# A change to a kernel

A Trainium2 kernel in raw Bass. Each change is traced through the code before it is run; then its result is given, and at the end why.

## The inputs

From the reference program:

~~~python
D_MODEL = 1024
BATCH = 1
SEQ = 512
DEPTH = 2
RET_HEADS = 4
RET_QK_DIM = 128
RET_V_DIM = 256
RET_QK_W = RET_HEADS * RET_QK_DIM
RET_V_W = RET_HEADS * RET_V_DIM
RET_CHUNK = 128
ROPE_BASE = 10000.0
POOL_WINDOWS = (2, 4, 8, 16)
POOL_GROUPS = 4
POOL_GROUP_DIM = D_MODEL // 8
POOL_W = POOL_GROUPS * POOL_GROUP_DIM
N_BRANCH = 2
IN_W = 2 * RET_QK_W + 2 * RET_V_W + POOL_W + N_BRANCH * D_MODEL
IN_SPLITS = (RET_QK_W, 2 * RET_QK_W, 2 * RET_QK_W + RET_V_W, 2 * RET_QK_W + 2 * RET_V_W,
             2 * RET_QK_W + 2 * RET_V_W + POOL_W, 2 * RET_QK_W + 2 * RET_V_W + POOL_W + D_MODEL)
N_EXPERTS = 16
N_GROUPS = 4
EXPERTS_PER_GROUP = N_EXPERTS // N_GROUPS
TOP_K = 2
D_EXPERT = D_MODEL // 2
MOE_BLOCK = 256
EPS = 1e-6
kernel_name = "hybrid_retention_pool_grouped_moe_adaln"
_drawn_inputs = setup_inputs
def setup_inputs(seed: int = 0) -> dict:
    key = jax.random.key(seed)
    ks = jax.random.split(key, 20)
    f32 = jnp.float32
    nrm = lambda k, shape, sc: jax.random.normal(k, shape, f32) * sc
    return {
        "x": nrm(ks[0], (BATCH, SEQ, D_MODEL), 1.0),
        "c": nrm(ks[1], (BATCH, D_MODEL), 1.0),
        "w_ada": nrm(ks[2], (DEPTH, D_MODEL, 6 * D_MODEL), 0.5 * D_MODEL ** -0.5),
        "b_ada": nrm(ks[3], (DEPTH, 6 * D_MODEL), 0.02),
        "norm1_g": 1.0 + nrm(ks[4], (DEPTH, D_MODEL), 0.02),
        "norm2_g": 1.0 + nrm(ks[5], (DEPTH, D_MODEL), 0.02),
        "w_in": nrm(ks[6], (DEPTH, D_MODEL, IN_W), D_MODEL ** -0.5),
        "w_ret_o": nrm(ks[7], (DEPTH, RET_V_W, D_MODEL), RET_V_W ** -0.5),
        "pool_w": nrm(ks[8], (DEPTH, POOL_GROUPS, POOL_GROUP_DIM, POOL_GROUP_DIM), POOL_GROUP_DIM ** -0.5),
        "pool_scale": 1.0 + nrm(ks[9], (DEPTH, POOL_W), 0.1),
        "w_pool_o": nrm(ks[10], (DEPTH, POOL_W, D_MODEL), POOL_W ** -0.5),
        "w_out": nrm(ks[11], (DEPTH, D_MODEL, D_MODEL), D_MODEL ** -0.5),
        "w_router": nrm(ks[12], (D_MODEL, N_EXPERTS), D_MODEL ** -0.5),
        "b_router": nrm(ks[13], (N_EXPERTS,), 0.01),
        "w_e_gate": nrm(ks[14], (DEPTH, N_EXPERTS, D_MODEL, D_EXPERT), D_MODEL ** -0.5),
        "w_e_up": nrm(ks[15], (DEPTH, N_EXPERTS, D_MODEL, D_EXPERT), D_MODEL ** -0.5),
        "w_e_down": nrm(ks[16], (DEPTH, N_EXPERTS, D_EXPERT, D_MODEL), D_EXPERT ** -0.5),
        "final_g": 1.0 + nrm(ks[17], (D_MODEL,), 0.02),
    }
def setup_inputs(seed=0):
    import zlib
    import numpy as np
    out = dict(_drawn_inputs(seed))
    spreads = {}
    factors = {}
    for name, (base, spread) in spreads.items():
        noise = np.random.default_rng([zlib.crc32(name.encode()), seed]).standard_normal(out[name].shape)
        drawn = base * np.exp(spread * noise) if base else spread * noise
        out[name] = __import__('jax').numpy.asarray(drawn.astype(out[name].dtype))
    for name, factor in factors.items():
        out[name] = (out[name] * factor).astype(out[name].dtype)
    return out
~~~

## The kernel

This version passes the check below. Parts that the changes do not touch are left out, as marked.

~~~python
from contextlib import ExitStack
import numpy as np
import concourse.bass as bass
from concourse import mybir
F32 = mybir.dt.float32
F32R = mybir.dt.float32r
I32 = mybir.dt.int32
ALU = mybir.AluOpType
ACT = mybir.ActivationFunctionType
AX = mybir.AxisListType.X
P = 128
D = 1024
T = 512
DEPTH = 2
NT = T // P
HEADS = 4
DK = 128
DV = 256
WINDOWS = (2, 4, 8, 16)
NE = 16
NG = 4
EPS = 1e-6
CAP = 128
LEVELS = T // CAP
NOV = 2 * T // CAP - 1
NSLOT = (NE + NOV) * CAP
GROUPS = [("q", 4), ("k", 4), ("v0", 4), ("v1", 4), ("u", 4), ("g0", 4), ("g1", 4), ("ap0", 4), ("P0", 2),
# ... lines 28 to 33 left out
MIX = sum(n for _, n in GROUPS)
EXP = 12
PROD = MIX + EXP * NE
NADA = 12
ADA_PIECES = 4
RAW_SLOTS = 8
W_SLOTS = 4
PRE = 4 * ADA_PIECES
RAW_MIX = MIX + NADA * ADA_PIECES
# ... lines 43 to 53 left out
STREAM = layer_stream()
RAW_OF_W = {s[1]: r for r, s in enumerate(STREAM) if s[0] == "w"}
# ... lines 56 to 112 left out
def build(nc, w, x_in, c_in, consts, rotary, ada_rows, pool_w, pool_scale, final_g, out):
# ... lines 114 to 116 left out
    y_rows = nc.dram_tensor("y_rows", (NSLOT, D), F32, kind="Internal").ap()
    with ExitStack() as ctx:
        def sem(name):
            return ctx.enter_context(nc.semaphore(name))
        at = (nc.sbuf_base + 63) // 64 * 64
# ... lines 122 to 125 left out
        def sb(name, shape, dtype, offset):
            return nc.alloc_sbuf_tensor_at(name, shape, dtype, offset=offset)
# ... lines 128 to 130 left out
        hT_hi = sb("hT_hi", [P, 8, T], F32R, region(16))
        hT_lo = sb("hT_lo", [P, 8, T], F32R, region(16))
        A = region(32)
# ... lines 134 to 138 left out
        yT_lo = sb("yT_lo", [P, 8, T], F32R, A + 16384)
        xg = sb("xg", [P, 2, D], F32, A)
        xgT_hi = sb("xgT_hi", [P, 2, D], F32R, A + 8192)
        xgT_lo = sb("xgT_lo", [P, 2, D], F32R, A + 16384)
# ... lines 143 to 149 stand in the diff
        o_w = sb("o_w", [P, 1024], F32, A + 12288)
        o_sig = sb("o_sig", [P, 2, 256], F32, A + 16384)
        o_hid = sb("o_hid", [P, 512], F32, A + 18432)
        o_hidT = sb("o_hidT", [P, 4, P], F32, A + 20480)
        hot = sb("hot", [P, 2, NT, P], F32, A + 24576)
        B = region(16)
        y = sb("y", [P, NT, D], F32, B)
# ... lines 157 to 162 stand in the diff
        rope = sb("rope", [P, 2, NT, DK], F32, C)
        u = sb("u", [P, NT, 512], F32, C)
        mixT = sb("mixT", [P, 4, T], F32, C + 8192)
# ... lines 166 to 171 left out
        h_nat = sb("h_nat", [P, 2, D], F32, Dr)
        sig_ret = sb("sig_ret", [P, NT, 512], F32, Dr)
        shift_row = sb("shift_row", [P, D], F32, region(4))
        scale_row = sb("scale_row", [P, D], F32, region(4))
        gate_row = sb("gate_row", [P, D], F32, region(4))
# ... lines 177 to 179 left out
        tmp = sb("tmp", [P, 2, 512], F32, region(4))
        const = sb("const", [P, NCONST], F32, region((NCONST * 4 + 1023) // 1024))
# ... lines 182 to 188 stand in the diff
            return sb(name, [P, n], F32, router_at - (n * 4 + 63) // 64 * 64)
        pscale = small("pscale", 4)
        cond = small("cond", 8)
        cond_raw = small("cond_raw", 8)
        wr_hi = small("wr_hi", 8 * NE, F32R)
        wr_lo = small("wr_lo", 8 * NE, F32R)
        y_ss = small("y_ss", 16)
        y_std = small("y_std", 16)
        y_rs = small("y_rs", 16)
# ... lines 198 to 203 stand in the diff
        s4b = router_small("s4b", 16)
        rt = router_small("rt", 64)
        pairs = router_small("pairs", 96)
        r1 = router_small("r1", 4)
        top = router_small("top", 8)
        wts = small("wts", 8)
# ... lines 210 to 213 left out
        ovn = router_small("ovn", 16)
# ... lines 215 to 222 left out
        ov_base = small("ov_base", 1)
        slot_i = small("slot_i", 8, I32)
        idx = small("idx", 16, I32)
        ov_range = small("ov_range", 2, I32)
# ... lines 227 to 233 stand in the diff
        ps = ctx.enter_context(nc.psum_tensor("ps", [P, 8, 512], F32))
        ident = k("ident")
# ... lines 236 to 238 left out
        w_used = sem("w_used")
# ... lines 240 to 243 left out
        unit_free = sem("unit_free")
# ... lines 245 to 249 left out
        x_std_ready = sem("x_std_ready")
        h_ready = sem("h_ready")
# ... lines 252 to 263 left out
        x_added = sem("x_added")
        x_final = sem("x_final")
        ada_mac = sem("ada_mac")
        ada_sum = sem("ada_sum")
        ada_row_ready = sem("ada_row_ready")
        ada_add_landed = sem("ada_add_landed")
        mod_stored = [sem(f"mod_stored{i}") for i in range(2)]
        x_saved = sem("x_saved")
        x_back = sem("x_back")
        rope_landed = sem("rope_landed")
        pw_landed = sem("pw_landed")
# ... lines 275 to 280 stand in the diff
        chosen_ready = sem("chosen_ready")
        pos_ready = sem("pos_ready")
        hot_ready = sem("hot_ready")
        idx_sum = sem("idx_sum")
        idx_ready = sem("idx_ready")
# ... lines 286 to 290 left out
        hid_ready = sem("hid_ready")
        hidT_ready = sem("hidT_ready")
# ... lines 293 to 300 stand in the diff
        ov_y = sem("ov_y")
        norm_done = sem("norm_done")
# ... lines 303 to 314 left out
        def unit_value(l, name, n):
            return l * NUNIT + (UNIT0[name] + n + 1)
        OV_STEPS = 22
        FILLS = 16 * -(-NOV * CAP // T)
        def apart(eng):
            eng.sem_inc(steps, 1)
# ... lines 321 to 327 left out
        def overflow_blocks(eng, l):
            apart(eng)
            start = eng.value_load(ov_range[0:1, 0:1], min_val=0, max_val=DEPTH * NOV)
            count = eng.value_load(ov_range[0:1, 1:2], min_val=0, max_val=NOV)
            return start, count
# ... lines 333 to 339 stand in the diff
            act.activation(cond[:], cond_raw[:], ACT.Sigmoid).then_inc(cond_sig, 1)
            def hi(l, q, r):
# ... lines 342 to 352 stand in the diff
                act.activation(dst, ps[:, bank].rearrange("p (a b) -> p a b", a=4) if len(dst.shape) == 3 else ps[:, bank],
                               ACT.Copy, scale=scale).then_inc(unit_hi, 1)
            def transposed_hi(l, name, dst, tiles, quads):
                n = 0
                for t in tiles:
                    for j in quads:
                        unit_hi_half(l, name, n, dst[:, 4 * j:4 * j + 4, t * P:(t + 1) * P])
                        n += 1
            def retention_head(l, h):
                for n in range(3):
                    i = 3 * h + n
                    act.wait_ge(kv_used, l * 12 + (i + 1 + 2))
                    act.activation(state[:, n], kv_sum[:, n], ACT.Copy, scale=GAMMA_C[h]).then_inc(state_ready, 1)
                for n in range(NT):
                    act.wait_ge(y_read, l * 16 + (4 * h + n + 1 + 2))
                    act.activation(y_sq[:], y[:, n, h * DV:(h + 1) * DV], ACT.Square,
                                   accum_out=y_ss[:, 4 * h + n:4 * h + n + 1])
# ... lines 370 to 373 left out
            def head_deviations(l, pair):
                act.activation(y_std[:, 8 * pair:8 * pair + 8], y_ss[:, 8 * pair:8 * pair + 8], ACT.Sqrt,
                               bias=k("eps"), scale=1.0 / DV).then_inc(y_std_ready, 1)
# ... lines 377 to 381 left out
            def read_group(l, g):
                name = NAMES[g]
                for t in range(NT):
                    if name in ("v0", "v1"):
                        half = int(name[1])
# ... lines 387 to 424 left out
            def expert(l, e, odd, last):
                E = l * NE + e
                q0 = l * PROD + e * EXP
# ... lines 428 to 436 left out
                def hidT(half):
                    act.wait_ge(hidT_ready, E * 2 + (half + 1))
                    act.activation(hidT_hi[:, 256 * half:256 * half + 256], ps[:, 6 + half, 0:256],
                                   ACT.Copy).then_inc(hidT_hi_ready, 1)
# ... lines 441 to 452 left out
                if not last:
                    hi_e(12)
                    hi_e(13)
# ... lines 456 to 476 stand in the diff
                        if LAST[NAMES[g]] == q:
                            read_group(l, g)
# ... lines 479 to 489 stand in the diff
                apart(act)
                with act.Fori(0, NE // 2 - 1) as j:
                    expert(l, j * 2, 0, False)
# ... lines 493 to 499 stand in the diff
                    with act.Fori(0, count) as slot:
                        b = slot + before
                        act.wait_ge(ov_step, b * OV_STEPS + 13)
                        for half in range(2):
# ... lines 504 to 518 stand in the diff
            v.sem_inc(y_read, 2)
            v.sem_inc(gated, 2)
# ... lines 521 to 528 left out
            v.sem_inc(x_final, NT)
            def lo(l, q, r):
                v.wait_ge(w_hi_ready, l * PROD + (q + 1))
                v.tensor_tensor(w_lo[:, q % W_SLOTS], raw[:, r % RAW_SLOTS], w_hi[:, q % W_SLOTS],
                                ALU.subtract).then_inc(raw_used, 1)
# ... lines 534 to 547 left out
            def ada_finish(a_all, scale):
# ... lines 549 to 554 left out
                one.then_inc(ada_row_ready, 1)
            for a in range(4):
# ... lines 557 to 559 left out
                             4 * a)
# ... lines 561 to 576 stand in the diff
                    if t >= 1:
                        for j in range(2):
                            unit_lo_half(l, name, 2 * (t - 1) + j, hT_hi, hT_lo, t - 1, j)
                for j in range(2):
                    unit_lo_half(l, name, 2 * (NT - 1) + j, hT_hi, hT_lo, NT - 1, j)
            def unit_lo_half(l, name, n, dst_hi, dst_lo, t, j):
# ... lines 583 to 585 left out
                v.tensor_tensor(dst_lo[where], ps[:, bank].rearrange("p (a b) -> p a b", a=4), dst_hi[where],
                                ALU.subtract).then_inc(unit_free, 1)
            def acc_wait(l, g, t):
                if t < 3:
                    v.wait_ge(acc_ready, l * (3 * NGROUP) + (3 * g + t + 1))
                else:
                    v.wait_ge(w_used, w_done(l, LAST[NAMES[g]]))
# ... lines 593 to 719 left out
            def route_tokens(l):
                lg3 = lg[:].rearrange("p (t e) -> p t e", e=NE)
# ... lines 722 to 733 left out
                def tt(dst, a, b, op):
                    one = v.tensor_tensor(dst, a, b, op)
                    v.drain()
                    return one
                def first_largest(dst3, src3, biggest, n, rev):
                    tt(dst3, src3, wide(biggest, n), ALU.is_equal)
                    tt(dst3, dst3, rev.unsqueeze(1).broadcast_to([P, NT, n]), ALU.mult)
                    v.tensor_reduce(r1[:], dst3, AX, ALU.max)
# ... lines 742 to 748 stand in the diff
                v.tensor_tensor(lg3, lg3, wide(r1[:]), ALU.subtract).then_inc(max_off, 1)
                v.wait_ge(exp_done, l + 1)
                v.tensor_reduce(r1[:], pr3, AX, ALU.add)
# ... lines 752 to 776 left out
                v.tensor_tensor(chosen[:], hot1[:], hot2[:], ALU.add).then_inc(chosen_ready, 1)
# ... lines 778 to 781 left out
                v.tensor_tensor(wts[:, 0:4], top[:, 0:4], r1[:], ALU.mult)
                v.tensor_tensor(wts[:, 4:8], top[:, 4:8], r1[:], ALU.mult)
# ... lines 784 to 796 stand in the diff
                    v.drain()
                for j in range(2):
# ... lines 799 to 804 stand in the diff
                v.drain()
# ... lines 806 to 830 left out
                tt(rt3, rt3, k("ecap").unsqueeze(1).broadcast_to([P, NT, NE]), ALU.add)
                tt(pos3, rt3, pos3, ALU.add)
                for j in range(2):
# ... lines 834 to 844 stand in the diff
                    cols = slice(512 * j, 512 * j + 512)
                    v.tensor_tensor(xgT_lo[:, slot, cols], ps[:, 4 + j], xgT_hi[:, slot, cols],
                                    ALU.subtract).then_inc(xgT_lo_ready, 1)
            def expert(l, e, odd, last):
                E = l * NE + e
                q0 = l * PROD + e * EXP
                def lo_e(n):
                    r = 12 * odd + n
                    v.wait_ge(w_hi_ready, q0 + (MIX + n + 1))
                    v.tensor_tensor(w_lo[:, n % W_SLOTS], raw[:, r % RAW_SLOTS], w_hi[:, n % W_SLOTS],
                                    ALU.subtract).then_inc(raw_used, 1)
                def hidden(half):
                    v.wait_ge(act_sig, E * 2 + (half + 1))
# ... lines 858 to 860 left out
                    v.tensor_tensor(hid[:, 256 * half:256 * half + 256], s, ps[:, half, 256:512],
                                    ALU.mult).then_inc(hid_ready, 1)
                def hidT(half):
                    v.wait_ge(hidT_hi_ready, E * 2 + (half + 1))
                    cols = slice(256 * half, 256 * half + 256)
# ... lines 866 to 879 left out
                if not last:
                    lo_e(12)
                    lo_e(13)
# ... lines 883 to 892 stand in the diff
                        if LAST[NAMES[g]] == q:
                            read_group(l, g)
                            misc(l, NAMES[g])
# ... lines 896 to 906 stand in the diff
                    expert(l, j * 2 + 1, 1, False)
                expert(l, NE - 2, 0, False)
                expert(l, NE - 1, 1, True)
                before, count = overflow_blocks(v, l)
                with v.If(count > 0):
                    v.wait_ge(w_used, l * PROD + (PROD + W_SLOTS))
                    apart(v)
                    with v.Fori(0, count) as slot:
# ... lines 915 to 920 left out
                        v.tensor_scalar(ov_base[:], ov_base[:], float(CAP), None, ALU.add).then_inc(ov_step, 1)
                        v.wait_ge(ov_step, b * OV_STEPS + 2)
                        v.tensor_copy(o_idx[:], ps[:, 6, 0:1]).then_inc(ov_step, 1)
                        v.wait_ge(ov_step, b * OV_STEPS + 4)
                        v.tensor_copy(o_xT[:, 0:4], ps[:, 4].rearrange("p (a b) -> p a b", a=4))
                        v.tensor_copy(o_xT[:, 4:8], ps[:, 5].rearrange("p (a b) -> p a b", a=4)).then_inc(ov_step, 1)
                        v.wait_ge(ov_step, b * OV_STEPS + 14)
# ... lines 928 to 930 left out
                        for half in range(2):
                            one = v.tensor_tensor(o_hid[:, 256 * half:256 * half + 256], o_sig[:, half],
                                                  ps[:, half, 256:512], ALU.mult)
                        one.then_inc(ov_step, 1)
# ... lines 935 to 959 stand in the diff
        def _(pe):
            pe.sem_inc(w_used, W_SLOTS)
            pe.sem_inc(xgT_ready, 2)
            pe.wait_ge(consts_landed, 16)
            def three_passes(dst, a_hi, a_lo, b_hi, b_lo, start, stop):
                pe.matmul(dst, a_lo, b_hi, start=start, stop=False)
                pe.matmul(dst, a_hi, b_lo, start=False, stop=False)
                return pe.matmul(dst, a_hi, b_hi, start=False, stop=stop)
            def group(l, g):
# ... lines 969 to 974 left out
                for j in range(n):
# ... lines 976 to 978 left out
                    for t in range(NT):
                        if j == 0:
                            pe.wait_ge(acc_free, l * (4 * NGROUP) + (4 * g + t + 1))
                        for i in range(2):
                            cols = slice(t * P, (t + 1) * P)
                            w_cols = slice(512 * i, 512 * i + 512)
                            mm = three_passes(ps[:, t], left_hi[:, 2 * j + i, cols], left_lo[:, 2 * j + i, cols],
                                              w_hi[:, s, w_cols], w_lo[:, s, w_cols],
                                              j == 0 and i == 0, j == n - 1 and i == 1)
                        if j == n - 1 and t < 3:
                            mm.then_inc(acc_ready, 1)
                    mm.then_inc(w_used, 1)
            def unit(l, name, n):
                pe.wait_ge(unit_free, l * NUNIT + (UNIT0[name] + n + 1))
                return ps[:, 4 + (UNIT0[name] + n) % 2]
            def units_done(l, name):
                n = UNITS[name]
                pe.wait_ge(unit_free, l * NUNIT + (UNIT0[name] + n + 2))
            def transposes(l, name, n, src):
                bank = unit(l, name, n)
# ... lines 999 to 1010 stand in the diff
                        cols = slice(n * P, (n + 1) * P)
                        one = pe.matmul(ps[:, 4 + h % 2, cols], kT[:, h, cols], qT[:, h, cols], start=True, stop=True)
# ... lines 1013 to 1099 left out
            def expert(l, e, odd, last):
                E = l * NE + e
                q0 = l * PROD + e * EXP
# ... lines 1103 to 1105 left out
                def gate_up(n):
                    half, j = n // 4, n % 4
# ... lines 1108 to 1110 left out
                    for i in range(2):
                        a = slice((2 * j + i) * P, (2 * j + i + 1) * P)
                        b = slice(512 * i, 512 * i + 512)
                        mm = three_passes(ps[:, half], xgT_hi[:, odd, a], xgT_lo[:, odd, a], w_hi[:, n % W_SLOTS, b],
                                          w_lo[:, n % W_SLOTS, b], j == 0 and i == 0, j == 3 and i == 1)
                    mm.then_inc(w_used, 1)
                def down(n):
# ... lines 1118 to 1123 left out
                    for i in range(2):
                        a = slice(j * P, (j + 1) * P)
                        b = slice(512 * i, 512 * i + 512)
                        mm = three_passes(ps[:, 2 + i], hidT_hi[:, a], hidT_lo[:, a], w_hi[:, n % W_SLOTS, b],
                                          w_lo[:, n % W_SLOTS, b], j == 0, j == 3)
                    mm.then_inc(w_used, 1)
                def hidden_transposes(half):
                    pe.wait_ge(hid_ready, E * 2 + (half + 1))
# ... lines 1132 to 1146 left out
                down(11)
            for a in range(4):
# ... lines 1149 to 1171 stand in the diff
                                  chosen[:, NE * s:NE * s + NE], start=s == 0, stop=s == t)
                for s in range(NT):
# ... lines 1174 to 1180 left out
                one.then_inc(idx_sum, 1)
                pe.wait_ge(acc_free, acc_value(l, NGROUP - 1, NT - 1))
                gathered_transposes(l * NE, 0)
                apart(pe)
                with pe.Fori(0, NE // 2 - 1) as j:
                    expert(l, j * 2, 0, False)
# ... lines 1187 to 1192 stand in the diff
                    apart(pe)
                    with pe.Fori(0, count) as slot:
                        b = slot + before
                        pe.wait_ge(ov_step, b * OV_STEPS + 1)
                        for n in range(8):
                            one = pe.matmul(ps[:, 6, 0:1], o_hot[:, n], k("tokid")[:, n % NT:n % NT + 1], start=n == 0, stop=n == 7)
                        one.then_inc(ov_step, 1)
                        pe.wait_ge(ov_x, b * 16 + 16)
                        pe.wait_ge(ov_step, b * OV_STEPS + 3)
                        for i in range(8):
                            one = pe.transpose(ps[:, 4 + i // 4, (i % 4) * P:(i % 4 + 1) * P], o_x[:, i * P:(i + 1) * P], ident)
                        one.then_inc(ov_step, 1)
                        pe.wait_ge(ov_step, b * OV_STEPS + 5)
                        for n in range(EXP):
                            if n == 8:
                                pe.wait_ge(ov_step, b * OV_STEPS + 15)
# ... lines 1209 to 1213 left out
                            for i in range(2):
                                piece = o_w[:, 512 * i:512 * i + 512]
                                if n < 8:
                                    mm = pe.matmul(ps[:, n // 4], o_xT[:, 2 * (n % 4) + i], piece,
                                                   start=n % 4 == 0 and i == 0, stop=n % 4 == 3 and i == 1)
                                else:
                                    mm = pe.matmul(ps[:, 2 + i], o_hidT[:, n - 8], piece, start=n == 8, stop=n == 11)
# ... lines 1221 to 1223 left out
        def _(pool):
# ... lines 1225 to 1233 left out
            for a in range(4):
                if a:
                    pool.wait_ge(ada_row_ready, a)
# ... lines 1237 to 1239 left out
            def broadcast_rows(dst, first, semaphore):
                src = mod[bass.ds(first, 2)].rearrange("a n -> (a n)").unsqueeze(0).broadcast_to([P, D])
                pool.dma_start(dst[:], src).then_inc(semaphore, 16)
            def expert(l, e, odd, last):
                E = l * NE + e
                if not last:
# ... lines 1246 to 1249 left out
                    pool.indirect_dma_start(xg[:, 1 - odd], None, h_rows,
                                            bass.IndirectOffsetOnAxis(ap=idx_next[:, 1 - odd:2 - odd], axis=0)
                                            ).then_inc(gathered[1 - odd], 16)
                pool.wait_ge(y_copied, E + 2)
# ... lines 1254 to 1266 stand in the diff
                pool.wait_ge(h_ready, l * 8 + 4)
                pool.wait_ge(x_saved, l * 16 + 16)
                apart(pool)
# ... lines 1270 to 1275 left out
                for a in range(NADA):
                    a_all = l * NADA + (4 + a)
                    pool.wait_ge(ada_row_ready, a_all)
# ... lines 1279 to 1281 left out
                    if a == 1:
                        for p in range(2):
                            pool.wait_ge(mod_stored[p], l * 96 + 48)
                        apart(pool)
                        broadcast_rows(gate_row, l * NADA + 4, gate_landed)
                    if a == 5:
                        for p in range(2):
                            pool.wait_ge(mod_stored[p], l * 96 + 80)
# ... lines 1290 to 1295 left out
                pool.wait_ge(x_added, l * 8 + 8)
                for p in range(2):
                    pool.wait_ge(mod_stored[p], l * 96 + 96)
                apart(pool)
                broadcast_rows(gate_row, l * NADA + 10, gate_landed)
                for t in range(NT):
# ... lines 1302 to 1307 stand in the diff
                apart(pool)
                pool.indirect_dma_start(xg[:, 0], None, h_rows, bass.IndirectOffsetOnAxis(ap=idx[:, 0:1], axis=0)
# ... lines 1310 to 1315 left out
                expert(l, NE - 1, 1, True)
                for p in range(2):
# ... lines 1318 to 1323 stand in the diff
                    with pool.Fori(0, count) as slot:
                        b = slot + before
                        e = pool.value_load(ov_expert[0:1, bass.ds(slot, 1)], min_val=0, max_val=NE - 1)
                        pool.wait_ge(ov_step, b * OV_STEPS + 3)
# ... lines 1328 to 1330 left out
                        for n in range(EXP):
                            pool.wait_ge(ov_step, b * OV_STEPS + (5 + n if n < 8 else 17 + n - 8))
# ... lines 1333 to 1335 left out
                        pool.wait_ge(ov_step, b * OV_STEPS + OV_STEPS)
                        apart(pool)
                        pool.dma_start(y_rows[bass.ds(slot * CAP + NE * CAP, CAP)], o_y[0:CAP]).then_inc(ov_y, 16)
                        pool.wait_ge(ov_y, b * 16 + 16)
# ... lines 1340 to 1352 stand in the diff
                apart(pool)
                pool.dma_start(out[t * P:(t + 1) * P], x[:, t]).then_inc(out_stored, 16)
            pool.wait_ge(out_stored, 16 * NT)
            for p in range(2):
                pool.wait_ge(mod_stored[p], 8 * (4 + DEPTH * NADA))
def weight_stream(w_ada, w_in, w_ret_o, w_pool_o, w_out, w_gate, w_up, w_down):
# ... lines 1359 to 1367 left out
    for l in range(DEPTH):
# ... lines 1369 to 1380 left out
        for e in range(NE):
            for half in range(2):
                cols = slice(256 * half, 256 * half + 256)
# ... lines 1384 to 1433 left out
~~~

## The check

Each version is built for the chip and then run in the instruction-level simulator with its race detector on. The run must end, and the outputs must be finite and agree with the reference within bounds. A version can fail by a data race, a semaphore race, a deadlock, NaN or inf, wrong values, a read of memory that it has not written, or a refusal by the build. The simulator fills memory that was never written with NaN and refuses most reads of bytes that still belong to an earlier tile.

## Change 1, to the kernel above

~~~diff
--- before.py
+++ after.py
@@ -143,7 +143,7 @@
         hid = sb("hid", [P, 512], F32, A + 24576)
         hidT_hi = sb("hidT_hi", [P, 512], F32R, A + 26624)
         hidT_lo = sb("hidT_lo", [P, 512], F32R, A + 28672)
-        y_pair = sb("y_pair", [P, 2, 2, D], F32, A)
+        y_pair = sb("y_pair", [P, NT, 2, D], F32, A)
         o_hot = sb("o_hot", [P, 8, P], F32, A)
         o_x = sb("o_x", [P, D], F32, A + 4096)
         o_xT = sb("o_xT", [P, 8, P], F32, A + 8192)
@@ -157,6 +157,7 @@
         ypT_hi = sb("ypT_hi", [P, 4, T], F32R, B)
         ypT_lo = sb("ypT_lo", [P, 4, T], F32R, B + 8192)
         y_out = sb("y_out", [P, 2, D], F32, B)
+        squares = sb("squares", [P, D], F32, B)
         o_y = sb("o_y", [P, D], F32, B + 8192)
         C = region(16)
         x = sb("x", [P, NT, D], F32, C)
@@ -182,7 +183,7 @@
         pw = sb("pw", [P, 4, P], F32, region(2))
         def small(name, n, dtype=F32):
             return sb(name, [P, n], dtype, region(((n * 4 + 63) // 64) * 64 / 1024))
-        router_at = A + 8192
+        router_at = B + 8192
         def router_small(name, n):
             nonlocal router_at
             router_at += (n * 4 + 63) // 64 * 64
@@ -198,6 +199,7 @@
         x_ss = small("x_ss", 4)
         x_std = small("x_std", 4)
         x_rs = small("x_rs", 4)
+        lgT = router_small("lgT", T)
         lg = router_small("lg", 64)
         probs = router_small("probs", 64)
         s4 = router_small("s4", 16)
@@ -227,7 +229,7 @@
         ov_expert = small("ov_expert", NOV, I32)
         o_idx = small("o_idx", 1, I32)
         idx_next = small("idx_next", 2, I32)
-        assert at <= 229344, at
+        assert at <= 229344 and router_at <= B + 16384
         def k(name):
             o, n = CONST_AT[name]
             return const[:, o:o + n]
@@ -275,6 +277,8 @@
         norm_rows = sem("norm_rows")
         gate_landed = sem("gate_landed")
         row_stored = [sem(f"row_stored{i}") for i in range(2)]
+        logitsT_ready = sem("logitsT_ready")
+        logitsT_copied = sem("logitsT_copied")
         logits_ready = sem("logits_ready")
         max_off = sem("max_off")
         exp_done = sem("exp_done")
@@ -293,8 +297,8 @@
         hidT_hi_ready = sem("hidT_hi_ready")
         hidT_lo_ready = sem("hidT_lo_ready")
         y_copied = sem("y_copied")
-        pair_in = [[sem(f"pair_in{i}{j}") for j in range(2)] for i in range(2)]
-        pair_scaled = sem("pair_scaled")
+        slots_ready = sem("slots_ready")
+        pair_in = [sem(f"pair_in{i}") for i in range(NT)]
         ov_step = sem("ov_step")
         ov_w = sem("ov_w")
         ov_x = sem("ov_x")
@@ -333,7 +337,6 @@
         @block.scalar
         def _(act):
             act.sem_inc(state_ready, 3)
-            act.sem_inc(y_copied, 1)
             act.wait_ge(consts_landed, 16)
             act.activation(wr_hi[:], k("wr"), ACT.Copy).then_inc(wr_hi_ready, 1)
             act.wait_ge(c_landed, 16)
@@ -342,11 +345,11 @@
                 act.wait_ge(landed[r % RAW_SLOTS], land_value(l, r))
                 act.wait_ge(w_used, l * PROD + (q + 1))
                 act.activation(w_hi[:, q % W_SLOTS], raw[:, r % RAW_SLOTS], ACT.Copy).then_inc(w_hi_ready, 1)
-            def row_deviations(l, which):
-                for t in range(NT):
-                    act.activation(h_nat[:, t % 2], x[:, t], ACT.Square, accum_out=x_ss[:, t:t + 1])
-                    act.drain()
-                act.activation(x_std[:], x_ss[:], ACT.Sqrt, bias=k("eps"), scale=1.0 / D).then_inc(x_std_ready, 1)
+            def row_deviations(t):
+                act.activation(squares[:], x[:, t], ACT.Square, accum_out=x_ss[:, t:t + 1])
+                act.drain()
+                act.activation(x_std[:, t:t + 1], x_ss[:, t:t + 1], ACT.Sqrt, bias=k("eps"),
+                               scale=1.0 / D).then_inc(x_std_ready, 1)
             def unit_hi_half(l, name, n, dst, scale=1.0):
                 act.wait_ge(unit_ready, unit_value(l, name, n))
                 bank = 4 + (UNIT0[name] + n) % 2
@@ -456,21 +459,17 @@
                     gathered_hi(E + 1, 1 - odd)
                     hi_e(14)
                     hi_e(15)
-                act.wait_ge(w_used, q0 + (MIX + EXP + W_SLOTS))
-                act.wait_ge(row_stored[odd], l * 160 + (e - odd) * 8 + 32)
-                for half in range(2):
-                    one = act.activation(y_out[:, odd, 512 * half:512 * half + 512], ps[:, 2 + half], ACT.Copy)
-                one.then_inc(y_copied, 1)
             def gathered_hi(E, slot):
                 for j in range(2):
                     act.wait_ge(xgT_ready, E * 2 + (j + 1 + 2))
                     act.activation(xgT_hi[:, slot, 512 * j:512 * j + 512], ps[:, 4 + j], ACT.Copy).then_inc(xgT_hi_ready, 1)
+            for q in range(W_SLOTS):
+                hi(0, q, RAW_OF_W[q])
             apart(act)
             with act.Fori(0, DEPTH) as l:
-                for q in range(W_SLOTS):
-                    hi(l, q, RAW_OF_W[q])
-                act.wait_ge(x_final, l * NT + NT)
-                row_deviations(l, 0)
+                for t in range(NT):
+                    act.wait_ge(x_final, l * NT + (t + 1))
+                    row_deviations(t)
                 transposed_hi(l, "h1", hT_hi, range(NT), range(2))
                 for q in range(MIX):
                     for g in range(NGROUP):
@@ -479,11 +478,14 @@
                             misc(l, NAMES[g])
                     if q + W_SLOTS < MIX:
                         hi(l, q + W_SLOTS, RAW_OF_W[q + W_SLOTS])
+                for t in range(NT):
+                    act.wait_ge(x_added, l * 8 + (4 + t + 1))
+                    row_deviations(t)
+                transposed_hi(l, "h2", hT_hi, range(NT), range(2))
+                act.wait_ge(logitsT_ready, l + 1)
+                act.activation(lgT[0:NE], ps[0:NE, 6], ACT.Copy).then_inc(logitsT_copied, 1)
                 for q in range(W_SLOTS):
                     hi(l, MIX + q, RAW_MIX + q)
-                act.wait_ge(x_added, l * 8 + 8)
-                row_deviations(l, 1)
-                transposed_hi(l, "h2", hT_hi, range(NT), range(2))
                 act.wait_ge(max_off, l + 1)
                 act.activation(probs[:], lg[:], ACT.Exp).then_inc(exp_done, 1)
                 gathered_hi(l * NE, 0)
@@ -493,7 +495,7 @@
                     expert(l, j * 2 + 1, 1, False)
                 expert(l, NE - 2, 0, False)
                 expert(l, NE - 1, 1, True)
-                act.wait_ge(idx_ready, l + 1)
+                act.wait_ge(slots_ready, l + 1)
                 before, count = overflow_blocks(act, l)
                 with act.If(count > 0):
                     apart(act)
@@ -504,15 +506,17 @@
                             one = act.activation(o_sig[:, half], ps[:, half, 0:256], ACT.Sigmoid)
                         one.then_inc(ov_step, 1)
                 act.nop()
-                for t in range(NT):
-                    act.wait_ge(pair_in[t % 2][0], l * 32 + 16 * (t // 2 + 1))
-                    act.activation(y_pair[:, t % 2, 0], y_pair[:, t % 2, 0], ACT.Copy,
-                                   scale=wts[:, t:t + 1]).then_inc(pair_scaled, 1)
-            act.wait_ge(x_final, DEPTH * NT + NT)
-            row_deviations(0, 0)
+                with act.If(l < DEPTH - 1):
+                    for q in range(W_SLOTS):
+                        hi(l + 1, q, RAW_OF_W[q])
+                act.nop()
+            for t in range(NT):
+                act.wait_ge(x_final, DEPTH * NT + (t + 1))
+                row_deviations(t)
         @block.vector
         def _(v):
             v.sem_inc(raw_used, RAW_SLOTS)
+            v.sem_inc(y_copied, 1)
             v.sem_inc(acc_free, 4)
             v.sem_inc(unit_free, 2)
             v.sem_inc(kv_used, 2)
@@ -561,16 +565,18 @@
                 if a:
                     v.wait_ge(mod_stored[(a - 1) % 2], 16 * ((a - 1) // 2 + 1))
                 ada_finish(a, a >= 2)
+            def inverse_deviation(before, t):
+                v.wait_ge(x_std_ready, before + (t + 1))
+                v.reciprocal(x_rs[:, t:t + 1], x_std[:, t:t + 1])
+                v.drain()
             def modulated_norm(l, which, name):
-                v.wait_ge(x_std_ready, l * 2 + (which + 1))
-                v.reciprocal(x_rs[:], x_std[:])
-                v.drain()
                 v.wait_ge(norm_rows, l * 64 + 32 * (which + 1))
                 for t in range(NT):
                     if t >= 2:
                         v.wait_ge(unit_ready, unit_value(l, name, 2 * (t - 2) + 1))
                         if which == 1:
                             v.wait_ge(row_stored[t % 2], l * 160 + 16)
+                    inverse_deviation(l * 8 + 4 * which, t)
                     v.scalar_tensor_tensor(h_nat[:, t % 2], x[:, t], x_rs[:, t:t + 1], scale_row[:], ALU.mult, ALU.mult)
                     v.drain()
                     v.tensor_tensor(h_nat[:, t % 2], h_nat[:, t % 2], shift_row[:], ALU.add).then_inc(h_ready, 1)
@@ -742,7 +748,7 @@
                     v.drain()
                     tt(dst3, dst3, wide(r1[:], n), ALU.is_equal)
                 v.wait_ge(logits_ready, l + 1)
-                tt(lg3, ps[:, 6, 0:64].rearrange("p (t e) -> p t e", e=NE),
+                tt(lg3, ps[:, 7, 0:64].rearrange("p (t e) -> p t e", e=NE),
                    k("br").unsqueeze(1).broadcast_to([P, NT, NE]), ALU.add)
                 v.tensor_reduce(r1[:], lg3, AX, ALU.max)
                 v.drain()
@@ -784,13 +790,11 @@
                 for j in range(2):
                     v.tensor_tensor(hotid[:, 64 * j:64 * j + 64].rearrange("p (t e) -> p t e", e=NE), hots[j],
                                     wide(k("tokid")), ALU.mult)
+                for q in range(W_SLOTS):
+                    lo(l, MIX + q, RAW_MIX + q)
                 v.wait_ge(pos_ready, l + 1)
                 v.tensor_copy(pos[:], ps[:, 7, 0:64])
-                v.tensor_scalar(ovn[:], ps[:, 7, 64:80], float(CAP), None, ALU.is_gt)
-                v.drain()
-                for level in range(2, LEVELS):
-                    v.scalar_tensor_tensor(ovn[:], ps[:, 7, 64:80], float(level * CAP), ovn[:], ALU.is_gt, ALU.add)
-                    v.drain()
+                v.drain()
                 for j in range(2):
                     tt(rt3, hots[j], pos3, ALU.mult)
                     v.tensor_reduce(posk[:, 4 * j:4 * j + 4], rt3, AX, ALU.add)
@@ -799,6 +803,13 @@
                     for t in range(NT):
                         one = v.tensor_scalar(hot[:, j, t], k("iota"), posk[:, 4 * j + t:4 * j + t + 1], None, ALU.is_equal)
                 one.then_inc(hot_ready, 1)
+                v.wait_ge(idx_sum, l + 1)
+                v.tensor_copy(idx[:], ps[:, 6, 64:80]).then_inc(idx_ready, 1)
+                v.tensor_scalar(ovn[:], ps[:, 7, 64:80], float(CAP), None, ALU.is_gt)
+                v.drain()
+                for level in range(2, LEVELS):
+                    v.scalar_tensor_tensor(ovn[:], ps[:, 7, 64:80], float(level * CAP), ovn[:], ALU.is_gt, ALU.add)
+                    v.drain()
                 v.memset(ovc[:, 0:16], 0.0)
                 v.memset(ovd[:, 0:16], 0.0)
                 v.tensor_copy(ovc[:, 16:32], ovn[:])
@@ -834,11 +845,10 @@
                     tt(rt3, hots[j], pos3, ALU.mult)
                     v.tensor_reduce(slotf[:, 4 * j:4 * j + 4], rt3, AX, ALU.add)
                     v.drain()
+                v.memset(ov_base[:], float(NE * CAP))
                 v.tensor_copy(slot_i[:], slotf[:])
-                v.memset(ov_base[:], float(NE * CAP))
-                v.drain()
-                v.wait_ge(idx_sum, l + 1)
-                v.tensor_copy(idx[:], ps[:, 6, 64:80]).then_inc(idx_ready, 1)
+                v.drain()
+                v.sem_inc(slots_ready, 1)
             def gathered_lo(E, slot):
                 for j in range(2):
                     v.wait_ge(xgT_hi_ready, E * 2 + (j + 1))
@@ -883,10 +893,16 @@
                     gathered_lo(E + 1, 1 - odd)
                     lo_e(14)
                     lo_e(15)
+                v.wait_ge(w_used, q0 + (MIX + EXP + W_SLOTS))
+                v.wait_ge(row_stored[odd], l * 160 + (e - odd) * 8 + 32)
+                for half in range(2):
+                    cols = slice(512 * half, 512 * half + 512)
+                    one = v.tensor_tensor(y_out[:, odd, cols], ps[:, 2 + half], gate_row[:, cols], ALU.mult)
+                one.then_inc(y_copied, 1)
+            for q in range(W_SLOTS):
+                lo(0, q, RAW_OF_W[q])
             apart(v)
             with v.Fori(0, DEPTH) as l:
-                for q in range(W_SLOTS):
-                    lo(l, q, RAW_OF_W[q])
                 modulated_norm(l, 0, "h1")
                 for q in range(MIX):
                     for g in range(NGROUP):
@@ -896,11 +912,10 @@
                             ada_step(l, g)
                     if q + W_SLOTS < MIX:
                         lo(l, q + W_SLOTS, RAW_OF_W[q + W_SLOTS])
-                for q in range(W_SLOTS):
-                    lo(l, MIX + q, RAW_MIX + q)
                 modulated_norm(l, 1, "h2")
                 route_tokens(l)
                 gathered_lo(l * NE, 0)
+                v.wait_ge(gate_landed, l * 32 + 32)
                 apart(v)
                 with v.Fori(0, NE // 2 - 1) as j:
                     expert(l, j * 2, 0, False)
@@ -935,25 +950,23 @@
                         v.wait_ge(ov_step, b * OV_STEPS + 16)
                         v.tensor_copy(o_hidT[:], ps[:, 6].rearrange("p (a b) -> p a b", a=4)).then_inc(ov_step, 1)
                         v.wait_ge(ov_step, b * OV_STEPS + 21)
-                        v.tensor_copy(o_y[:, 0:512], ps[:, 2])
-                        v.tensor_copy(o_y[:, 512:1024], ps[:, 3]).then_inc(ov_step, 1)
+                        v.tensor_tensor(o_y[:, 0:512], ps[:, 2], gate_row[:, 0:512], ALU.mult)
+                        v.tensor_tensor(o_y[:, 512:1024], ps[:, 3], gate_row[:, 512:1024], ALU.mult).then_inc(ov_step, 1)
                         v.drain()
                 v.nop()
-                v.wait_ge(gate_landed, l * 32 + 32)
+                with v.If(l < DEPTH - 1):
+                    for q in range(W_SLOTS):
+                        lo(l + 1, q, RAW_OF_W[q])
+                v.nop()
                 for t in range(NT):
-                    v.wait_ge(pair_in[t % 2][1], l * 32 + 16 * (t // 2 + 1))
-                    v.wait_ge(pair_scaled, l * NT + (t + 1))
-                    s = y_pair[:, t % 2, 0]
-                    v.scalar_tensor_tensor(s, y_pair[:, t % 2, 1], wts[:, 4 + t:5 + t], s, ALU.mult, ALU.add)
+                    v.wait_ge(pair_in[t], l * 32 + 32)
+                    v.scalar_tensor_tensor(x[:, t], y_pair[:, t, 0], wts[:, t:t + 1], x[:, t], ALU.mult, ALU.add)
                     v.drain()
-                    v.tensor_tensor(s, s, gate_row[:], ALU.mult)
-                    v.drain()
-                    v.tensor_tensor(x[:, t], x[:, t], s, ALU.add).then_inc(x_final, 1)
-            v.wait_ge(x_std_ready, DEPTH * 2 + 1)
-            v.reciprocal(x_rs[:], x_std[:])
-            v.drain()
-            v.wait_ge(norm_rows, DEPTH * 64 + 16)
+                    v.scalar_tensor_tensor(x[:, t], y_pair[:, t, 1], wts[:, 4 + t:5 + t], x[:, t], ALU.mult,
+                                           ALU.add).then_inc(x_final, 1)
+            v.wait_ge(norm_rows, DEPTH * 64 + 48)
             for t in range(NT):
+                inverse_deviation(DEPTH * 8, t)
                 v.scalar_tensor_tensor(x[:, t], x[:, t], x_rs[:, t:t + 1], scale_row[:], ALU.mult,
                                        ALU.mult).then_inc(norm_done, 1)
         @block.tensor
@@ -999,12 +1012,10 @@
                 for i in range(4):
                     one = pe.transpose(bank[:, i * P:(i + 1) * P], src[:, i * P:(i + 1) * P], ident)
                 one.then_inc(unit_ready, 1)
-            def norm_transposes(l, which, name):
-                for t in range(NT):
-                    pe.wait_ge(h_ready, l * 8 + (4 * which + t + 1))
-                    for j in range(2):
-                        transposes(l, name, 2 * t + j, h_nat[:, t % 2, 512 * j:512 * j + 512])
-                units_done(l, name)
+            def norm_transposes(l, which, name, t):
+                pe.wait_ge(h_ready, l * 8 + (4 * which + t + 1))
+                for j in range(2):
+                    transposes(l, name, 2 * t + j, h_nat[:, t % 2, 512 * j:512 * j + 512])
             def retention_pair(l, h0):
                 def score(h):
                     for n in range(NT):
@@ -1149,23 +1160,32 @@
                 ada_reduce(a)
             apart(pe)
             with pe.Fori(0, DEPTH) as l:
-                norm_transposes(l, 0, "h1")
+                for t in range(NT):
+                    norm_transposes(l, 0, "h1", t)
+                units_done(l, "h1")
                 pe.wait_ge(y_copied, l * NE + 1)
                 for g in range(NGROUP):
                     group(l, g)
                     misc(l, NAMES[g])
                     if 1 <= g <= NADA:
                         ada_reduce(l * NADA + (4 + g - 1))
-                norm_transposes(l, 1, "h2")
+                for half in range(2):
+                    for t in ((0, 1, 2), (3,))[half]:
+                        norm_transposes(l, 1, "h2", t)
+                    pe.wait_ge(unit_free, unit_value(l, "h2", 4 * half + 3) + 2)
+                    cols = slice(256 * half, 256 * half + 256)
+                    for i in range(8):
+                        e = slice(NE * i, NE * i + NE)
+                        mm = three_passes(ps[0:NE, 6, cols], wr_hi[:, e], wr_lo[:, e], hT_hi[:, i, cols], hT_lo[:, i, cols],
+                                          i == 0, i == 7)
+                mm.then_inc(logitsT_ready, 1)
+                pe.wait_ge(logitsT_copied, l + 1)
+                pe.wait_ge(ada_row_ready, l * NADA + (4 + NADA))
                 for t in range(NT):
-                    for i in range(8):
-                        cols = slice(t * P, (t + 1) * P)
-                        e = slice(NE * i, NE * i + NE)
-                        mm = three_passes(ps[:, 6, NE * t:NE * t + NE], hT_hi[:, i, cols], hT_lo[:, i, cols],
-                                          wr_hi[:, e], wr_lo[:, e], i == 0, i == 7)
-                mm.then_inc(logits_ready, 1)
+                    one = pe.matmul(ps[:, 7, NE * t:NE * t + NE], lgT[0:NE, t * P:(t + 1) * P], ident[0:NE, 0:NE],
+                                    start=True, stop=True)
+                one.then_inc(logits_ready, 1)
                 pe.wait_ge(chosen_ready, l + 1)
-                pe.wait_ge(ada_row_ready, l * NADA + (4 + NADA))
                 for t in range(NT):
                     for s in range(t + 1):
                         pe.matmul(ps[:, 7, NE * t:NE * t + NE], k("ones") if s < t else k("before"),
@@ -1187,6 +1207,7 @@
                     expert(l, j * 2 + 1, 1, False)
                 expert(l, NE - 2, 0, False)
                 expert(l, NE - 1, 1, True)
+                pe.wait_ge(slots_ready, l + 1)
                 before, count = overflow_blocks(pe, l)
                 with pe.If(count > 0):
                     pe.wait_ge(y_copied, l * NE + (NE + 1))
@@ -1254,13 +1275,13 @@
                 apart(pool)
                 pool.dma_start(y_rows[bass.ds(e * CAP, CAP)], y_out[0:CAP, odd]).then_inc(row_stored[odd], 16)
             apart(pool)
+            for p in range(2):
+                pool.wait_ge(mod_stored[p], 32)
+            broadcast_rows(shift_row, 0, norm_rows)
+            broadcast_rows(scale_row, 2, norm_rows)
             with pool.Fori(0, DEPTH) as l:
                 pool.wait_ge(x_final, l * NT + NT)
-                for p in range(2):
-                    pool.wait_ge(mod_stored[p], l * 96 + 32)
                 apart(pool)
-                broadcast_rows(shift_row, l * NADA, norm_rows)
-                broadcast_rows(scale_row, l * NADA + 2, norm_rows)
                 pool.dma_start(x_state, x[:].rearrange("p t d -> p (t d)")).then_inc(x_saved, 16)
                 pool.dma_start(pw[:].rearrange("p g d -> p (g d)"), pool_w[bass.ds(l, 1)].rearrange("o p n -> (o p) n")).then_inc(pw_landed, 16)
                 pool.dma_start(pscale[:], pool_scale[bass.ds(l, 1)].rearrange("o p n -> (o p) n")).then_inc(pw_landed, 16)
@@ -1302,6 +1323,8 @@
                     pool.wait_ge(h_ready, l * 8 + (4 + t + 1))
                     apart(pool)
                     pool.dma_start(h_rows[t * P:(t + 1) * P], h_nat[:, t % 2]).then_inc(row_stored[t % 2], 16)
+                broadcast_rows(shift_row, l * NADA + NADA, norm_rows)
+                broadcast_rows(scale_row, l * NADA + (NADA + 2), norm_rows)
                 for p in range(2):
                     pool.wait_ge(row_stored[p], l * 160 + 32)
                 pool.wait_ge(idx_ready, l + 1)
@@ -1318,6 +1341,7 @@
                     pool.wait_ge(row_stored[p], l * 160 + 160)
                 pool.wait_ge(y_filled, l * FILLS + FILLS)
                 apart(pool)
+                pool.wait_ge(slots_ready, l + 1)
                 before, count = overflow_blocks(pool, l)
                 with pool.If(count > 0):
                     apart(pool)
@@ -1340,13 +1364,11 @@
                 apart(pool)
                 pool.nop()
                 for t in range(NT):
-                    if t >= 2:
-                        pool.wait_ge(x_final, l * NT + (NT + t - 1))
-                    apart(pool)
                     for j in range(2):
-                        pool.indirect_dma_start(y_pair[:, t % 2, j], None, y_rows,
+                        pool.indirect_dma_start(y_pair[:, t, j], None, y_rows,
                                                 bass.IndirectOffsetOnAxis(ap=slot_i[:, 4 * j + t:4 * j + t + 1], axis=0)
-                                                ).then_inc(pair_in[t % 2][j], 16)
+                                                ).then_inc(pair_in[t], 16)
+            pool.wait_ge(norm_rows, DEPTH * 64 + 32)
             pool.dma_start(scale_row[:], final_g.broadcast_to([P, D])).then_inc(norm_rows, 16)
             for t in range(NT):
                 pool.wait_ge(norm_done, t + 1)
~~~

### Trace

1. The diff in order.
 - Memory: `y_pair` grows from 16 KiB to 32 KiB at A. `squares` takes B..B+4096. The router smalls move from A+8192 to B+8192, and `lgT` (2 KiB) joins them.
 - Semaphores: `logitsT_ready`, `logitsT_copied` and `slots_ready` are new, `pair_in` becomes a flat list, one per tile, and `pair_scaled` goes.
 - ScalarE: `row_deviations(t)` works per tile. The y_out copy is removed, `lgT` is copied from bank 6, and the first four `hi` calls of a layer move to the previous layer's end.
 - VectorE: `inverse_deviation` works per tile, and logits are read from bank 7. `idx` comes early, the gate is folded into y_out and o_y, `lo` calls move, and the final sum is shorter.
 - TensorE: logits go transposed into bank 6, then back into bank 7.
 - Pool: the shift/scale broadcasts move before the loop and to each layer's late part, the pair gathers lose their throttle, and a `norm_rows` wait is added.

2. Space. `y_pair` is 4·2·1024·4 = 32768 bytes, exactly region A. `lgT` takes 2048 bytes, and the printed router smalls have at most 96 floats each, well within 8192. The added assert covers `router_at`. The total `at` does not grow.

3. Does `squares` hit live bytes? It overlays y, ypT_hi and y_out slot 0. At a layer's start, `x_final` follows the gathers, which follow `row_stored[p] >= l*160 + 160`, so y_out has been stored. In the middle, `x_added` at l*8+4+t+1 follows tile t's last mix product, which PE runs after P0 and P1, so ypT_hi is no longer read. Expert 0's y_out write comes much later, after DVE has consumed `x_std_ready`. Closed.

4. Does the router area collide with the earlier gather? `idx_ready` now fires before the overflow arithmetic, so xg and xgT can be filled meanwhile. They lie in A, the router smalls at B+8192 and above, and y_out ends at B+8192. `o_y` covers B+8192..12288, written by DVE after routing. `hot` shares bytes with `hid` and `hidT_hi`. DVE writes `hid` only after `v.wait_ge(idx_sum, l + 1)`, when PE has read `hot`. ACT writes `hidT_hi` after a chain through `hid_ready`.

5. Deviation counts. ACT increments `x_std_ready` 8 times a layer. DVE waits for l*8+4*which+t+1: 1..4, 5..8, 9..12, 13..16, and at the end 17..20. ACT's waits on `x_final` are l*4+t+1, with the initial 4 from DVE. They match.

6. Transposed logits. For half 0, PE waits `unit_value(l,"h2",3)+2`. With two initial credits this means units 0..3 are free, so tiles 0 and 1, columns 0..255. For half 1, n=7 covers all tiles. Half 1's start flag clears the bank's bits, but half 0 is already complete and its data stay. ACT reads 16 partitions of bank 6 after `logitsT_ready`, and PE waits `logitsT_copied`. Bank 7 is entered after `ada_row_ready >= l*NADA+16`, as the position product was before. The second product has K=16, M=128, N=16 from SBUF into PSUM, which is legal. PE overwrites bank 7 only after `chosen_ready`, past DVE's read.

7. Later reads of bank 7. `ovn` is read after `idx_sum`, while PE may use banks 4 and 5. PE's `hidden_transposes(1)`, whose bank 7 result ACT reads as `ps[:, 6 + half, 0:256]`, waits for `hid_ready`, and DVE increments that only after `route_tokens`. No overlap there.

8. Could the moved weight halves deadlock? ACT issues `hi(l, MIX+q)` before its `max_off` wait. DVE increments `max_off` and `chosen_ready` first and only then waits `w_hi_ready`. At the layer's end, ACT waits w_used (l+1)*PROD+q+1, which the last expert's products satisfy given four credits, and DVE follows. The If on l < DEPTH-1 is the same on both. The stream order lines are left out; these four were already taken first in a layer.

9. `y_copied`, `slots_ready` and the final sum. The initial credit moves to DVE together with all increments. `slots_ready` follows a drain, and ACT, PE and pool wait for it before loading `ov_range` or `slot_i`. `pair_in[t]` gets 32 a layer and is awaited at l*32+32, so both gathers must be complete. The two adds on x are separated by a drain.

10. `norm_rows` counts. 32 come before the loop, 32 in the middle of layer 0 (64), 32 late (96). The waits are 32, 64, 96, 128, and the late pair of layer 1 gives 160. Pool waits 160, issues the final load, and DVE waits 176. In the last layer, rows 24..27 are broadcast, and `8 * (4 + DEPTH * NADA)` = 224 per parity means 28 rows are stored, so those rows exist. The late broadcasts overwrite `shift_row` and `scale_row` only after h_ready l*8+8, by which DVE's reads are done.

11. Are the source rows in DRAM finished when the late broadcasts read them? Rows land in `mod` through stores counted 16 each on `mod_stored[parity]`. After n rows per parity the count is 16n. The removed wait was `mod_stored[p] >= l*96 + 32` at the start of layer l; for l=1 that is 128, eight rows per parity, covering rows 0..15. The late broadcasts of layer 0 read `l * NADA + NADA` = 12, 13 and then 14, 15. The last wait before them on pool is `mod_stored[p] >= l*96 + 96` = 96, six rows per parity, rows 0..11. Rows 12..15 are not covered.

12. Does something else order them? Their rows are a = 8..11 of the layer's NADA loop, after `pool.wait_ge(ada_row_ready, a_all)`, which concerns the SBUF row being ready. The later printed pool waits are `x_added`, `h_ready`, and nothing on `mod_stored` beyond 96; the `row_stored` waits come after the broadcasts. DVE waits for the store of row a-1 before finishing row a in the initial loop. If the layers do the same (lines left out), rows 12..14 are covered transitively. Row 15 would be awaited only when row 16 is produced, in layer 1. The `scale_row` broadcast reads rows 14 and 15. A wait in omitted lines 1290 to 1295 is unlikely, since the later 96 wait would then be redundant.

13. Does the shared issuing queue help? The Trainium skill's page on DMA bandwidth and descriptors says that two DMAs through the same engine or queue are not ordered: a DMA reading what an earlier one wrote must wait for the earlier one's completion semaphore. So the store of `mod` row 15 and the broadcast reading it are unordered in layer 0, and likewise row 27 in layer 1 (wait 192, needed 224). The pre-loop broadcasts do have `mod_stored[p] >= 32`.

14. Weighing. The SBUF and PSUM moves close. The late broadcasts lack the 128-count wait that left with the loop-start block. In time the store probably lands before the read, so values may be right, but the race detector should see a DRAM write and read with no order. The forecast is a data race on `mod`; the residual doubt is a wait in the omitted lines.

Verdict before the run: it fails with a data race (chance of passing: 17 in 100).

### Result

The version passed the check.

## Why change 1 passed

A near version read memory that it had not written, or went out of bounds:

~~~text
RuntimeError: Attempt to read data for sbuf tensor rt_117 (id: 74) accessed memory that's potentially conflicting with
  - xgT_hi_61 (line 127, 
~~~

From that version to this one:

~~~diff
--- before.py
+++ after.py
@@ -184,5 +184,5 @@
         def small(name, n, dtype=F32):
             return sb(name, [P, n], dtype, region(((n * 4 + 63) // 64) * 64 / 1024))
-        router_at = A + 8192
+        router_at = B + 8192
         def router_small(name, n):
             nonlocal router_at
@@ -230,5 +230,5 @@
         o_idx = small("o_idx", 1, I32)
         idx_next = small("idx_next", 2, I32)
-        assert at <= 229344, at
+        assert at <= 229344 and router_at <= B + 16384
         def k(name):
             o, n = CONST_AT[name]
~~~

The easiest place to break was the router's scratch. The change moves `v.tensor_copy(idx[:], ps[:, 6, 64:80]).then_inc(idx_ready, 1)` ahead of the overflow arithmetic. Pool can then gather expert 0's rows, PE can transpose them and ScalarE can write `xgT_hi` at A+8192..A+16384, while VectorE still reads `rt`, for example in `tt(pos3, rt3, pos3, ALU.add)`.

The line that keeps this right is `router_at = B + 8192`. `y_out` ends at B+8192 and the assert holds the scratch below B+16384. `o_y`, which overlays it, is written only in the overflow blocks, after routing.

The near version has `router_at = A + 8192`. Its message names a read of `rt` that conflicts with `xgT_hi`, the pair this line separates. The passing kernel before the change kept the scratch in A safely, because `idx_ready` was raised last, after `slot_i`.

The rule, that a buffer must not be overlaid while it is still read, comes from the code's offsets and the message.

The late `shift_row` and `scale_row` broadcasts drew no report. The printed lines do not show which wait covers their last source rows.

The trace in hindsight. Steps 12 to 14 carried the wrong forecast; step 11's count, that a wait of 96 covers rows 0 to 11 only, is right. Step 12 says a wait "is unlikely, since the later 96 wait would then be redundant", and step 14 turns that guess into a missing order. The 96 is only the largest `mod_stored` wait printed on pool before layer 0's late broadcasts. Who stores rows 12 to 15, and which wait the layer's ADA steps carry, is not printed. The initial steps do print `v.wait_ge(mod_stored[(a - 1) % 2], 16 * ((a - 1) // 2 + 1))`, a route through VectorE that step 12 itself saw. The version has these same broadcasts and ran without a race; what ordered row 15 stays unproved. Step 13's warning about one DMA queue is sound for the chip, but its conclusion that the store of row 15 and the broadcast are unordered does not follow, because neither the engine that issues that store nor every wait around it is printed.

Step 4 met the real risk and closed it correctly, but step 14 gave it one clause. Step 4 also left out `ypT_lo`, which overlays the new scratch at B+8192. It is safe: PE computes the transposed logits after the layer's mix products, and `lgT` is written only after `logitsT_ready`.

To carry over. When a completion signal is moved earlier, list every buffer that its waiters overwrite and check that the signalling engine's remaining reads and writes touch none of those bytes. When a printed wait looks too small for a moved DMA read, treat unprinted stores and waits as unknown before forecasting a race.
